# A change to a kernel

A Trainium2 kernel in raw Bass. Each change is traced through the code before it is run; then its result is given, and at the end why.

## The inputs

From the reference program:

~~~python
D_MODEL = 1024
BATCH = 1
SEQ = 1024
DEPTH = 1
HEAD_DIM = 64
N_Q_HEADS = 8
N_KV_HEADS = 2
GROUP = N_Q_HEADS // N_KV_HEADS
ATTN_WIDTH = N_Q_HEADS * HEAD_DIM
KV_WIDTH = N_KV_HEADS * HEAD_DIM
WINDOW = 128
BLOCK = 128
ROPE_THETA = 10000.0
LRU_WIDTH = D_MODEL // 2
LRU_HEADS = 8
LRU_BLOCK = LRU_WIDTH // LRU_HEADS
LRU_C = 8.0
CONV_WIDTH = 4
N_EXPERTS = 32
TOP_K = 4
D_EXPERT = D_MODEL
SWIGLU_LIMIT = 7.0
SWIGLU_ALPHA = 1.702
MOE_CHUNK = 128
NORM_EPS = 1e-6
NEG_INF = -1e30
IN_SPLITS = (ATTN_WIDTH, KV_WIDTH, KV_WIDTH, LRU_WIDTH, LRU_WIDTH, D_MODEL, D_MODEL)
IN_WIDTH = sum(IN_SPLITS)
kernel_name = "hybrid_swa_sink_rglru_moe_block"
_drawn_inputs = setup_inputs
def setup_inputs(seed: int = 0) -> dict:
    key = jax.random.key(seed)
    ks = jax.random.split(key, 24)
    f32 = jnp.float32
    nrm = lambda k, shape, scale: jax.random.normal(k, shape, f32) * scale
    a0 = jax.random.uniform(ks[9], (DEPTH, LRU_WIDTH), f32, 0.9, 0.999)
    s0 = a0 ** (1.0 / LRU_C)
    lru_lambda = jnp.log(s0) - jnp.log1p(-s0)
    return {
        "x": nrm(ks[0], (BATCH, SEQ, D_MODEL), 1.0),
        "positions": jnp.broadcast_to(jnp.arange(SEQ, dtype=jnp.int32), (BATCH, SEQ)),
        "norm_mix_g": 1.0 + nrm(ks[1], (DEPTH, D_MODEL), 0.02),
        "w_in": nrm(ks[2], (DEPTH, D_MODEL, IN_WIDTH), D_MODEL ** -0.5),
        "conv_w": nrm(ks[3], (DEPTH, CONV_WIDTH, LRU_WIDTH), CONV_WIDTH ** -0.5),
        "conv_b": nrm(ks[4], (DEPTH, LRU_WIDTH), 0.01),
        "w_rg": nrm(ks[5], (DEPTH, LRU_HEADS, LRU_BLOCK, LRU_BLOCK), LRU_BLOCK ** -0.5),
        "b_rg": nrm(ks[6], (DEPTH, LRU_WIDTH), 0.01),
        "w_ig": nrm(ks[7], (DEPTH, LRU_HEADS, LRU_BLOCK, LRU_BLOCK), LRU_BLOCK ** -0.5),
        "b_ig": nrm(ks[8], (DEPTH, LRU_WIDTH), 0.01),
        "lru_lambda": lru_lambda,
        "attn_sinks": nrm(ks[10], (DEPTH, N_Q_HEADS), 0.5),
        "w_attn_o": nrm(ks[11], (DEPTH, ATTN_WIDTH, D_MODEL), ATTN_WIDTH ** -0.5),
        "w_lru_o": nrm(ks[12], (DEPTH, LRU_WIDTH, D_MODEL), LRU_WIDTH ** -0.5),
        "w_out": nrm(ks[13], (DEPTH, D_MODEL, D_MODEL), D_MODEL ** -0.5),
        "norm_ffn_g": 1.0 + nrm(ks[14], (DEPTH, D_MODEL), 0.02),
        "w_router": nrm(ks[15], (DEPTH, D_MODEL, N_EXPERTS), D_MODEL ** -0.5),
        "b_router": nrm(ks[16], (DEPTH, N_EXPERTS), 0.01),
        "w_gate_up": nrm(ks[17], (DEPTH, N_EXPERTS, D_MODEL, 2 * D_EXPERT), D_MODEL ** -0.5),
        "b_gate_up": nrm(ks[18], (DEPTH, N_EXPERTS, 2 * D_EXPERT), 0.01),
        "w_down": nrm(ks[19], (DEPTH, N_EXPERTS, D_EXPERT, D_MODEL), D_EXPERT ** -0.5),
        "b_down": nrm(ks[20], (DEPTH, N_EXPERTS, D_MODEL), 0.01),
        "norm_final_g": 1.0 + nrm(ks[21], (D_MODEL,), 0.02),
    }
def setup_inputs(seed=0):
    import zlib
    import numpy as np
    out = dict(_drawn_inputs(seed))
    spreads = {}
    factors = {'b_rg': 22.093,
     'b_ig': 7.015,
     'attn_sinks': 8.0,
     'b_gate_up': 8.0,
     'b_down': 8.0,
     'norm_final_g': 7.556}
    for name, (base, spread) in spreads.items():
        noise = np.random.default_rng([zlib.crc32(name.encode()), seed]).standard_normal(out[name].shape)
        drawn = base * np.exp(spread * noise) if base else spread * noise
        out[name] = __import__('jax').numpy.asarray(drawn.astype(out[name].dtype))
    for name, factor in factors.items():
        out[name] = (out[name] * factor).astype(out[name].dtype)
    return out
~~~

## The kernel

This version passes the check below. Parts that the changes do not touch are left out, as marked.

~~~python
import concourse.bass as bass
from concourse import mybir
from contextlib import ExitStack
import math
SEQ, D = 1024, 1024
P = 128
NT = SEQ // P
KD = D // P
HALF = 512
N_Q, N_KV, HD = 8, 2, 64
GROUP = N_Q // N_KV
QW, KVW, LW = N_Q * HD, N_KV * HD, D // 2
LM = LW // P
CONV = 4
NE, TOPK = 32, 4
# ... lines 16 to 18 left out
NU = 6
SLOTS = 8
# ... lines 21 to 23 left out
UNIT = KD * HALF
SHIFT = 4
SUBS = 24
NBUF = 4
# ... lines 28 to 47 left out
def hybrid_decoder_block(nc, x, positions, norm_mix_g, w_in, conv_w, conv_b, w_rg, b_rg, w_ig, b_ig,
# ... lines 49 to 69 left out
    with ctx:
# ... lines 71 to 75 left out
        def sub_unit(n):
            if n < 16:
                return n // 4, 2 * (n % 4)
            return 4 + (n - 16) // 2 % 2, 4 * ((n - 16) // 4) + 2 * (n % 2)
# ... lines 80 to 94 left out
        w_hi = over("w_hi", [P, NBUF, 2 * HALF], at_ring, 2 * UNIT)
        w_lo = over("w_lo", [P, NBUF, 2 * HALF], at_ring, 3 * UNIT)
# ... lines 97 to 102 left out
        def f32r_view(name, slot_, shape):
            return nc.alloc_sbuf_tensor_at(name, [P] + shape, f32r, offset=at_ring + 4 * int(slot_ * UNIT))
# ... lines 105 to 122 left out
        merged = unit_view(region_m[:, 0:KD * SEQ], KD)
# ... lines 124 to 132 left out
        place = [ring[:, (i + SHIFT) % SLOTS * UNIT:((i + SHIFT) % SLOTS + 1) * UNIT] for i in range(NU)]
# ... lines 134 to 159 left out
        g_hi = [over(f"g_hi{n}", [P, 2 * P], at_m, 7 * SEQ + n * 2 * P)[:] for n in range(2)]
        o_hi, o_lo = pieces("o_hi", OBUF, HALF), pieces("o_lo", OBUF, HALF)
        ow_hi = pieces("ow_hi", 2 * GROUP, P)
        bstage = half_slot(4, 2)[:, 0:3 * D]
# ... lines 164 to 170 stand in the diff
        h2T, gffn = take(D), take(D)
        logit = take(NT * NE).rearrange("p (t e) -> p t e", t=NT)
# ... lines 173 to 191 left out
        mask_b = scratch(NE * NT // 2).bitcast(bf16).rearrange("p (t e) -> p t e", t=NT)
        oh4 = scratch(NT * TOPK * NE).rearrange("p (t k e) -> p t k e", t=NT, k=TOPK)
        at_slot = scratch(NT * NE).rearrange("p (t e) -> p t e", t=NT)
# ... lines 195 to 207 left out
        ones_b, tri_b = sb("ones_b", [P, P], bf16), sb("tri_b", [P, P], bf16)
        iota_e = sb("iota_e", [P, NE])
# ... lines 210 to 229 left out
        psum = ctx.enter_context(nc.psum_tensor("psum", [P, 8 * HALF], f32))
        def bank(n, count=1):
            return psum[:, n * HALF:(n + count) * HALF]
# ... lines 233 to 251 left out
        gate_mm, sgate_done, merged_done = (sem(n) for n in ("gate_mm", "sgate_done", "merged_done"))
        gate_hi, gate_lo, o_hi_done, o_lo_done, ow_hi_done, o_mm = (
            sem(n) for n in ("gate_hi", "gate_lo", "o_hi_done", "o_lo_done", "ow_hi_done", "o_mm"))
        wo_hi_done, wo_lo_done, m_hi_done, m_lo_done = (sem(n) for n in ("wo_hi_done", "wo_lo_done", "m_hi_done", "m_lo_done"))
        columns_done, columns_mm = sem("columns_done"), sem("columns_mm")
        bias_in, bias_done, filled = sem("bias_in"), sem("bias_done"), sem("filled")
        wo_mm, x2_done, h2_done, h2T_mm, h2T_done, logit_mm, logit_done = (
            sem(n) for n in ("wo_mm", "x2_done", "h2_done", "h2T_mm", "h2T_done", "logit_mm", "logit_done"))
        xb_in, acc_out, h2_out = ([sem(f"{n}{q}") for q in range(2)] for n in ("xb_in", "acc_out", "h2_out"))
        gffn_in = sem("gffn_in")
        gexp_in, gexp_done, mask_done, rank_mm, slot_done, entry_built, scattered, count_mm, table_done = (
            sem(n) for n in ("gexp_in", "gexp_done", "mask_done", "rank_mm", "slot_done", "entry_built", "scattered",
                             "count_mm", "table_done"))
        w_arrived = [sem(f"w_arrived{i}") for i in range(NU)]
        first_built, first_meta = sem("first_built"), sem("first_meta")
        rank_read, rowsT_mm, rowsT_done, meta_in, tmeta_in, add_at_done = (
            sem(n) for n in ("rank_read", "rowsT_mm", "rowsT_done", "meta_in", "tmeta_in", "add_at_done"))
        rows_in, trows_in = sem("rows_in"), sem("trows_in")
        hi_done, lo_done, sub_mm, rows_lo_done, act_lo_done = (
            sem(n) for n in ("hi_done", "lo_done", "sub_mm", "rows_lo_done", "act_lo_done"))
# ... lines 272 to 292 left out
        def _(sp):
# ... lines 294 to 331 left out
            for j in range(2, KD):
                sp.wait_ge(gate_mm, KD * (j - 1))
                gates(j)
            sp.wait_ge(gate_mm, KD * KD - KD // 2)
            sp.dma_start(wo_sb[0], w_out_v[:, :, 0:HALF]).then_inc(wo_in[0], 16)
            sp.wait_ge(gate_mm, KD * KD)
            sp.dma_start(wo_sb[1], w_out_v[:, :, HALF:D]).then_inc(wo_in[1], 16)
            sp.wait_ge(o_mm, 16 * KD)
            def unit(i, e):
                col = (0, D, HALF, D + HALF, 0, HALF)[i]
                src = wgu_v if i < 4 else wdn_v
                s_ = src[:, e, :, col:col + HALF] if isinstance(e, int) else (
                    src[:, ds(e, 1), :, col:col + HALF].rearrange("p a k n -> p (a k) n"))
                sp.dma_start(wu[i], s_).then_inc(w_arrived[i], 16)
            sp.wait_ge(xb_in[0], 16)
# ... lines 347 to 352 stand in the diff
                sp.wait_ge(acc_out[q], 16 * (NT // 2))
                sp.wait_ge(h2_out[q], 16 * (NT // 2))
            for i in range(2):
                unit(i, 0)
            sp.wait_ge(rows_in, 16)
# ... lines 358 to 388 left out
        def _(pe):
            mm = nc.tensor.matmul
# ... lines 391 to 403 left out
            def branch(n):
# ... lines 405 to 408 left out
                if kind in ("r", "i"):
                    if kind == "r" and th == 0:
                        pe.wait_ge(conv_done, m + 1)
                    mm(bank(4 + n % 4), bd[:, "ri".index(kind), m, :], xc[:, m, toks], start=True, stop=True).then_inc(branch_mm, 1)
# ... lines 413 to 432 left out
            def project_kv(b, ks):
                if b >= 1 and ks[0] == 0:
                    pe.wait_ge(rope_k_done, b)
                    pe.wait_ge(v_done, b)
                toks = slice(b * P, (b + 1) * P)
                for k in ks:
                    if b == 0:
                        pe.wait_ge(in_lo_done, 2 * KD + k + 1)
                    h_, l_ = hT_hi[:, k, toks], hT_lo[:, k, toks]
                    last = three(bank(1)[:, 0:2 * KVW], h_, l_, wkv_hi[:, k, :], wkv_lo[:, k, :], k == 0, k == KD - 1)
                if ks[-1] == KD - 1:
                    last.then_inc(kv_mm, 1)
# ... lines 445 to 466 left out
            def scores(b):
                pe.wait_ge(qkT_done, 2 * (b + 1))
                if b >= 1:
                    pe.wait_ge(score_read, 2 * b)
                if b >= 2:
                    pe.wait_ge(oT_done, b - 1)
                keys = [(0, 2, b % 4)] if b % 4 < 3 else [(0, 1, 3), (1, 1, 0)]
                for h in range(GROUP):
                    for at_, width, slot_ in keys:
                        for g in range(N_KV):
                            rows = slice(64 * g, 64 * g + 64)
                            c = h * 2 * P + at_ * P
                            last = mm(bank(2 + 2 * g, 2)[:, c:c + width * P], qT[rows, h, :],
                                      kT[rows, slot_ * P:(slot_ + width) * P], start=True, stop=True)
                last.then_inc(score_mm, 1)
# ... lines 482 to 509 left out
            def gate_piece(n):
# ... lines 511 to 516 left out
                for q in range(2):
                    if j >= 1 and k == 0:
                        pe.wait_ge(sgate_done, 4 * j - 2 + 2 * q)
                    cols = slice(q * P, (q + 1) * P)
                    for th in range(2):
                        mm(gate_bank(th, q), hi[:, cols], hT_hi[:, k, th * HALF:(th + 1) * HALF], start=first, stop=False)
                    for th in range(2):
                        mm(gate_bank(th, q), hi[:, cols], hT_lo[:, k, th * HALF:(th + 1) * HALF], start=False, stop=False)
                    for th in range(2):
                        last = mm(gate_bank(th, q), lo[:, cols], hT_hi[:, k, th * HALF:(th + 1) * HALF], start=False, stop=final)
# ... lines 527 to 532 stand in the diff
                project_q(s, range(4, 6))
                if s >= 2:
# ... lines 535 to 549 stand in the diff
            gate_piece(1)
            gate_piece(2)
# ... lines 552 to 560 left out
            def out_pieces(j, lo_, hi_):
                for p_ in range(16 * j + lo_, 16 * j + hi_):
# ... lines 563 to 566 left out
                    if p_ == 16 * j and j >= 1:
                        pe.wait_ge(merged_done, 2 * j)
                    pe.wait_ge(o_lo_done, p_ + 1)
# ... lines 570 to 572 left out
            for j in range(KD):
# ... lines 574 to 577 left out
                done = LEAD
                for k in range(KD):
# ... lines 580 to 586 stand in the diff
                    pe.wait_ge(h2T_done, 2 * t - 1)
                for k in range(KD):
                    last = tr(bank(4, 2)[:, k * P:(k + 1) * P], h2[t % 2][:, k * P:(k + 1) * P], ident[:])
                last.then_inc(h2T_mm, 1)
            def router_mm(t):
# ... lines 592 to 594 left out
                for k in range(KD):
                    q = k % QUART
                    last = mm(bank(6)[NE * q:NE * (q + 1), 0:P], wrt[:, k, :], h2T[:, k * P:(k + 1) * P],
                              start=(k < QUART), stop=(k >= QUART))
                last.then_inc(logit_mm, 1)
            def router_sum(t):
                pe.wait_ge(h2T_done, 2 * t + 2)
# ... lines 602 to 630 stand in the diff
                if 2 <= t < NT + 2:
                    router_sum(t - 2)
# ... lines 633 to 647 left out
            def rows_turn():
                for k in range(KD):
                    last = tr(bank(6, 2)[:, k * P:(k + 1) * P], rows_g[:, k * P:(k + 1) * P], ident[:])
                last.then_inc(rowsT_mm, 1)
            pe.sem_inc(sub_mm, NBUF)
            pe.sem_inc(tgate_mm)
# ... lines 654 to 665 stand in the diff
            BIAS_COL = (0, D, HALF, D + HALF, 2 * D, 2 * D + HALF)
            with pe.Fori(0, MAXS // GROUP_STEPS) as group:
                with pe.If(group * GROUP_STEPS < total):
                    with pe.Fori(0, GROUP_STEPS) as nth:
                        j = group * (GROUP_STEPS) + nth
                        with pe.If(j < total):
# ... lines 672 to 675 left out
                            def piece(n):
                                i, k0 = sub_unit(n)
# ... lines 678 to 681 left out
                                pe.wait_ge(hi_done, j * SUBS + n + 1)
                                for q in range(2):
                                    ks = slice((k0 + q) * P, (k0 + q + 1) * P)
# ... lines 685 to 687 left out
                                pe.wait_ge(lo_done, j * SUBS + n + 1)
# ... lines 689 to 705 left out
                            for n in range(SUBS):
# ... lines 707 to 722 left out
                                if n == NEXT_ROWS_AT:
                                    with pe.If(more > 0):
                                        wait_reg(pe, rows_in, j * 16 + 32)
# ... lines 726 to 750 left out
        def _(act):
# ... lines 752 to 809 left out
            for m in range(LM):
                act.wait_ge(om_done, m + 1)
                act.activation(xr[:, m, 3:3 + SEQ], xr[:, m, 3:3 + SEQ], ACT.Sqrt, scale=-1.0).then_inc(sqrt_done, 1)
# ... lines 813 to 824 left out
            def gate_high(n):
# ... lines 826 to 828 left out
                if n >= 2:
                    act.wait_ge(gate_mm, n - 1)
                act.activation(g_hi[n % 2], g_sb[j % 2][:, k, :], ACT.Copy, scale=gmix[:, k:k + 1]).then_inc(gate_hi, 1)
            def qkT_out(b):
# ... lines 833 to 835 left out
                act.activation(qT, bank(6), ACT.Copy).then_inc(qkT_done, 1)
                act.activation(kT[:, (b + 1) % 4 * P:((b + 1) % 4 + 1) * P], bank(7)[:, 0:P], ACT.Copy).then_inc(qkT_done, 1)
            def pT_out(b, g):
# ... lines 839 to 841 left out
                act.activation(pT[g], bank(6, 2), ACT.Copy).then_inc(pT_done, 1)
# ... lines 843 to 850 left out
            def oT_out(b):
# ... lines 852 to 854 left out
                act.activation(oT[:, :, b * P:(b + 1) * P], value_bank(b).rearrange("p (h q) -> p h q", h=GROUP),
                               ACT.Copy).then_inc(oT_done, 1)
# ... lines 857 to 878 left out
            def weight_high(r):
# ... lines 880 to 884 left out
                act.activation(ow_hi[r % 8], (wao_sb, wlo_sb)[q][:, k, j * P:(j + 1) * P], ACT.Copy).then_inc(ow_hi_done, 1)
            def out_high(p_):
                r, th = p_ // 2, p_ % 2
                k, q = r // 2 % 4, r % 2
                if p_ == 0:
                    act.wait_ge(oT_done, NT)
                if p_ >= OBUF:
                    act.wait_ge(o_mm, p_ - OBUF + 1)
                act.activation(o_hi[p_ % OBUF], (oT, lruT)[q][:, k, th * HALF:(th + 1) * HALF], ACT.Copy).then_inc(o_hi_done, 1)
            def sigmoids(j):
                act.wait_ge(gate_mm, KD * (j + 1))
                if j >= 1:
                    act.wait_ge(merged_done, 2 * j)
                for q in range(2):
                    for th in range(2):
# ... lines 900 to 905 stand in the diff
            for r in range(1, 8):
                weight_high(r)
            for p_ in range(OBUF):
                out_high(p_)
            for j in range(KD):
                last = j == KD - 1
                if not last:
# ... lines 913 to 919 stand in the diff
                for p_ in range(4, 7):
                    out_high(16 * j + p_)
# ... lines 922 to 931 left out
            def h2T_out(t):
# ... lines 933 to 935 left out
                act.activation(h2T, bank(4, 2), ACT.Copy).then_inc(h2T_done, 1)
            def part_out(t):
                act.wait_ge(logit_mm, 2 * t + 1)
                act.activation(part, bank(6)[:, 0:P], ACT.Copy).then_inc(h2T_done, 1)
            def wo_high(q):
                half = q // 4
                if q % 4 == 0:
                    act.wait_ge(wo_in[half], 16)
                    act.wait_ge(gate_mm, (KD * KD - KD // 2, KD * KD)[half])
                cols = slice((q % 4) * D, (q % 4 + 1) * D)
# ... lines 946 to 963 stand in the diff
                if t >= 2:
                    part_out(t - 2)
                act.wait_ge(x2_done, t + 1)
# ... lines 967 to 969 left out
                act.activation(h2[t % 2], xb[t % 2], ACT.Square, accum_out=ssq[:, 1, t:t + 1]).then_inc(ssq_done, 1)
                act.wait_ge(ssq_done, NT + t + 1)
                act.activation(rms[:, 1, t:t + 1], ssq[:, 1, t:t + 1], ACT.Sqrt, bias=eps[:], scale=1.0 / D).then_inc(rms_done, 1)
                if t + 2 < NT:
# ... lines 974 to 986 stand in the diff
            def rowsT_out():
                act.activation(rows_hi[:], bank(6, 2), ACT.Copy).then_inc(rowsT_done, 1)
            def high(n, j):
                i, k0 = sub_unit(n)
                if k0 == 0:
                    wait_reg(act, w_arrived[i], j * 16 + 16)
                act.wait_ge(sub_mm, j * SUBS + n + 1)
                act.activation(w_hi[:, n % NBUF, :], place[i][:, k0 * HALF:(k0 + 2) * HALF], ACT.Copy).then_inc(hi_done, 1)
# ... lines 995 to 1003 left out
            with act.Fori(0, MAXS // GROUP_STEPS) as group:
                with act.If(group * GROUP_STEPS < total):
                    with act.Fori(0, GROUP_STEPS // 2) as nth:
                        pair = group * (GROUP_STEPS // 2) + nth
                        for u in range(2):
                            j = pair * 2 + u
                            with act.If(j < total):
# ... lines 1011 to 1014 left out
                                def actT_out(half):
                                    act.wait_ge(actT_mm, j * 2 + half + 1)
                                    act.activation(act_hi[:, half * HALF:(half + 1) * HALF], bank(2 * half), ACT.Copy).then_inc(actT_done, 1)
# ... lines 1018 to 1021 left out
                                for n in range(NBUF, SUBS):
# ... lines 1023 to 1031 left out
                                    if n == 17:
                                        with act.If(tail > 0):
                                            wait_reg(act, trowsT_mm, before + 1)
                                            act.activation(rowsT_tail, bank(7)[:, 0:KD * TAIL], ACT.Copy).then_inc(trowsT_done, 1)
# ... lines 1036 to 1039 left out
                                with act.If(tail > 0):
                                    wait_reg(act, tactT_mm, before + 1)
                                    act.activation(actT_tail, bank(3)[:, 0:2 * P], ACT.Copy).then_inc(tactT_done, 1)
# ... lines 1043 to 1067 left out
        def _(pool):
# ... lines 1069 to 1097 left out
            g.memset(ones_b[:], 1.0).then_inc(small_built, 1)
# ... lines 1099 to 1124 left out
            pool.wait_ge(merged_done, 2 * KD)
            g.dma_start(gffn, norm_ffn_g[0][None, :].to_broadcast([P, D])).then_inc(gffn_in, 16)
            for t in range(2):
                g.dma_start(xb[t], x_t[t]).then_inc(xb_in[t], 16)
# ... lines 1129 to 1134 left out
            def scatter(t):
                pool.wait_ge(slot_done, t + 1)
                for k in range(TOPK):
                    g.indirect_dma_start(out=slot_tab, out_offset=bass.IndirectOffsetOnAxis(ap=slot_i[:, t, k:k + 1], axis=0),
                                         in_=entry[:, t, k, :], in_offset=None, bounds_check=NE * SEQ - 1,
                                         oob_is_err=False).then_inc(scattered, 16)
            pool.wait_ge(entry_built, 3)
            pool.wait_ge(filled, 16 * (NE * SEQ // (P * FILL)))
            for t in range(NT):
                pool.wait_ge(x2_done, t + 1)
                g.dma_start(acc_t[t], xb[t % 2]).then_inc(acc_out[t % 2], 16)
                pool.wait_ge(h2_done, t + 1)
                g.dma_start(h2_t[t], h2[t % 2]).then_inc(h2_out[t % 2], 16)
# ... lines 1148 to 1156 stand in the diff
            chunks = slot_tab[0:NE * SEQ].rearrange("(c s) w -> c s w", s=P)
            quarters = slot_tab[P:].rearrange("(c s) w -> c s w", s=TAIL)
            def gather(u):
                g.indirect_dma_start(out=rows_g, out_offset=None, in_=h2_rows,
                                     in_offset=bass.IndirectOffsetOnAxis(ap=meta[:, u, 0:1], axis=0),
                                     bounds_check=SEQ - 1, oob_is_err=False).then_inc(rows_in, 16)
            def tail_rows(u, e, c):
                for q in range(QUART):
                    g.dma_start(meta_t[TAIL * q:TAIL * (q + 1), u, :],
                                quarters[ds(e * (SEQ // TAIL) + c * QUART, 1)].rearrange("a s w -> (a s) w")).then_inc(tmeta_in, 16)
            def tail_gather(u, nth):
                wait_reg(pool, tmeta_in, nth * (16 * QUART) + 16 * QUART)
                g.tensor_tensor(out=add_at[:, u:u + 1], in0=meta_t[:, u, 2:3], in1=quart[:], op=ALU.add).then_inc(add_at_done, 1)
                g.indirect_dma_start(out=rows_tg[0:TAIL], out_offset=None, in_=h2_rows,
                                     in_offset=bass.IndirectOffsetOnAxis(ap=meta_t[0:TAIL, u, 0:1], axis=0),
# ... lines 1172 to 1177 stand in the diff
            for half in (slice(0, HALF), slice(HALF, 3 * QC), slice(3 * QC, D)):
                signal = tadded if half.start == 3 * QC else added
# ... lines 1180 to 1187 left out
            with pool.Fori(0, MAXS // GROUP_STEPS) as group:
                with pool.If(group * GROUP_STEPS < total):
                    with pool.Fori(0, GROUP_STEPS // 2) as nth:
                        pair = group * (GROUP_STEPS // 2) + nth
                        for u in range(2):
                            j = pair * 2 + u
                            with pool.If(j < total):
# ... lines 1195 to 1198 left out
                                with pool.If(more > 0):
                                    g.dma_start(meta[:, 1 - u, :], chunks[ds(e_next * (SEQ // P) + c_next, 1)].rearrange("a s w -> (a s) w")).then_inc(meta_in, 16)
# ... lines 1201 to 1211 left out
                                g.indirect_dma_start(out=acc_rows, out_offset=bass.IndirectOffsetOnAxis(ap=meta[:, u, 0:1], axis=0),
                                                     in_=yrow[u], in_offset=None, bounds_check=SEQ - 1, oob_is_err=False,
                                                     compute_op=ALU.add).then_inc(added, 16)
                                with pool.If(tail > 0):
                                    wait_reg(pool, add_at_done, before + 1)
                                    wait_reg(pool, ty_done, before + 2)
                                    g.indirect_dma_start(out=acc_rows.rearrange("t (q c) -> (t q) c", q=QUART),
                                                         out_offset=bass.IndirectOffsetOnAxis(ap=add_at[:, u:u + 1], axis=0),
                                                         in_=yrow_t, in_offset=None, bounds_check=SEQ * QUART - 1, oob_is_err=False,
                                                         compute_op=ALU.add).then_inc(tadded, 16)
# ... lines 1222 to 1224 left out
        def _(dve):
# ... lines 1226 to 1238 left out
            def hT_low(t):
                dve.wait_ge(hT_hi_done, t + 1)
                v.tensor_tensor(out=hT_lo[:, :, t * P:(t + 1) * P], in0=bank(2 * (t % 2), 2).rearrange("p (k n) -> p k n", k=KD),
                                in1=hT_hi[:, :, t * P:(t + 1) * P].bitcast(f32), op=ALU.subtract).then_inc(hT_lo_done, 1)
            in_at = [0]
            def in_low(dst, src, hi):
                for k in range(KD):
                    in_at[0] += 1
                    dve.wait_ge(in_hi_done, in_at[0])
                    v.scalar_tensor_tensor(out=dst[:, k, :], in0=src[:, k, :], scalar=gmix[:, k:k + 1], in1=hi[:, k, :].bitcast(f32),
                                           op0=ALU.mult, op1=ALU.subtract).then_inc(in_lo_done, 1)
# ... lines 1250 to 1311 left out
            for m in range(LM):
# ... lines 1313 to 1316 left out
                v.scalar_tensor_tensor(out=xr[:, m, 3:3 + SEQ], in0=a2, scalar=1.0, in1=xr[:, m, 3:3 + SEQ],
                                       op0=ALU.add, op1=ALU.mult).then_inc(om_done, 1)
            for m in range(LM):
                dve.wait_ge(sqrt_done, m + 1)
                then(v.tensor_tensor(out=xr[:, m, 3:3 + SEQ], in0=xr[:, m, 3:3 + SEQ], in1=igate[:, m, :], op=ALU.mult))
                v.tensor_tensor_scan(igate[:, m, :], xc[:, m, :], xr[:, m, 3:3 + SEQ], 0.0, ALU.mult, ALU.add).then_inc(scan_done, 1)
# ... lines 1323 to 1329 left out
            def rope(b, heads, mm_done, rope_done):
# ... lines 1331 to 1343 left out
                v.tensor_tensor(out=qk[:, heads, 32:64], in0=pa, in1=pb, op=ALU.add).then_inc(rope_done, 1)
            def rope_q(b):
                rope(b, slice(0, N_Q), q_mm, rope_q_done)
            def rope_kv(b):
                rope(b, slice(N_Q, N_Q + N_KV), kv_mm, rope_k_done)
                v.tensor_copy(vrow[:, (b + 1) % 4, :], bank(1)[:, KVW:2 * KVW]).then_inc(v_done, 1)
            def score_scale(b, g):
# ... lines 1351 to 1353 left out
                v.scalar_tensor_tensor(out=prob_of(b, g), in0=bank(2 + 2 * g, 2).rearrange("p (h k) -> p h k", h=GROUP),
                                       scalar=HD ** -0.5, in1=bc((mask[:] if b else mask_first)[:, None, :], [P, GROUP, 2 * P]),
                                       op0=ALU.mult, op1=ALU.add).then_inc(score_read, 1)
            def score_max(b, g):
# ... lines 1358 to 1362 left out
                v.tensor_tensor(out=esink[:, hs], in0=sink[:, hs], in1=negm[:, hs], op=ALU.add).then_inc(negm_done, 1)
# ... lines 1364 to 1370 left out
            def gate_low(n):
                j, k = n // KD, n % KD
                dve.wait_ge(gate_hi, n + 1)
                v.scalar_tensor_tensor(out=g_lo[j % 2][:, k, :], in0=g_sb[j % 2][:, k, :], scalar=gmix[:, k:k + 1],
                                       in1=g_hi[n % 2].bitcast(f32), op0=ALU.mult, op1=ALU.subtract).then_inc(gate_lo, 1)
            def wo_low(q):
                half, cols = q // 4, slice((q % 4) * D, (q % 4 + 1) * D)
                dve.wait_ge(wo_hi_done, q + 1)
                v.tensor_tensor(out=wo_lo[half][:, cols], in0=wo_sb[half].rearrange("p k n -> p (k n)")[:, cols],
                                in1=wo_hi[half][:, cols].bitcast(f32), op=ALU.subtract).then_inc(wo_lo_done, 1)
# ... lines 1381 to 1386 left out
            def out_low(p_):
                r, th = p_ // 2, p_ % 2
                k, q = r // 2 % 4, r % 2
                dve.wait_ge(o_hi_done, p_ + 1)
                v.tensor_tensor(out=o_lo[p_ % OBUF], in0=(oT, lruT)[q][:, k, th * HALF:(th + 1) * HALF],
                                in1=o_hi[p_ % OBUF].bitcast(f32), op=ALU.subtract).then_inc(o_lo_done, 1)
            def bias_part(j):
                if j == 0:
                    dve.wait_ge(bias_in, 96)
                    then(v.tensor_scalar(bstage[0:96, D:2 * D], bstage[0:96, D:2 * D], 1.0, None, ALU.add))
                    then(v.tensor_copy(bias3[0:96, :], bstage[0:96, :]))
                if j in (1, 2):
                    cols = slice(3 * HALF * (j - 1), 3 * HALF * j)
                    then(v.tensor_tensor(out=bstage[0:96, cols], in0=bstage[0:96, cols], in1=bias3[0:96, cols], op=ALU.subtract))
                if j in (3, 4):
                    rows = slice(32 * (j - 2), 32 * (j - 1))
                    then(v.tensor_copy(bias3[rows, :], bstage[rows, :]))
                if j in (5, 6):
                    cols = slice(3 * HALF * (j - 5), 3 * HALF * (j - 4))
                    v.tensor_tensor(out=bstage[64:96, cols], in0=bstage[64:96, cols], in1=bias3[64:96, cols],
                                    op=ALU.subtract).then_inc(bias_done, 1)
            rope_kv(0)
# ... lines 1409 to 1414 stand in the diff
                    rope_q(s)
                score_scale(b, 0)
                score_scale(b, 1)
                if s == NT:
# ... lines 1419 to 1425 stand in the diff
                    gate_low(2)
                normalise(b, 0)
# ... lines 1428 to 1433 left out
            def merge(j, th):
                dve.wait_ge(o_mm, 16 * j + 12 + th + 1)
                dve.wait_ge(sgate_done, 4 * j + 4)
                mg = merged[:, j, th * HALF:(th + 1) * HALF]
                v.tensor_tensor(out=mg, in0=sgate[th][0], in1=bank((6 + 2 * th) % 8), op=ALU.mult)
# ... lines 1439 to 1444 stand in the diff
            for r in range(1, 8):
                weight_low(r)
            for p_ in range(OBUF):
                out_low(p_)
            for j in range(KD):
                last = j == KD - 1
                if not last:
# ... lines 1452 to 1463 stand in the diff
                    out_low(16 * j + p_)
                weight_low(8 * (j + 1))
# ... lines 1466 to 1478 left out
            def top(t):
                dve.wait_ge(logit_mm, 2 * t + 2)
                v.tensor_tensor(out=logit[:, t, :], in0=bank(6)[:, P:P + NE], in1=brt[:], op=ALU.add).then_inc(logit_done, 1)
                dve.wait_ge(logit_done, t + 1)
                then(v.max(top_v[:, t, :], logit[:, t, :]))
                v.tensor_tensor(out=gate4[:, t, :], in0=top_v[:, t, 0:TOPK], in1=bc(top_v[:, t, 0:1], [P, TOPK]),
                                op=ALU.subtract).then_inc(gexp_in, 1)
                then(v.max_index(top_i[:, t, :], top_v[:, t, :], logit[:, t, :]))
                then(v.tensor_copy(top_f[:, t, :], top_i[:, t, :]))
                then(v.tensor_tensor(out=oh4[:, t], in0=bc(iota_e[:, None, :], [P, TOPK, NE]),
                                     in1=bc(top_f[:, t, 0:TOPK, None], [P, TOPK, NE]), op=ALU.is_equal))
                with nc.allow_low_precision(reason="zeros and ones"):
                    v.tensor_reduce(out=mask_b[:, t, :], in_=oh4[:, t].rearrange("p k e -> p e k"), axis=AX,
                                    op=ALU.max).then_inc(mask_done, 1)
            def place_rows(t):
                dve.wait_ge(gexp_done, t + 1)
                then(v.reciprocal(gsum[:, t:t + 1], gsum[:, t:t + 1]))
                if t == 0:
# ... lines 1497 to 1503 stand in the diff
                then(v.tensor_reduce(out=slot_f[:, t, :], in_=oh4[:, t], axis=AX, op=ALU.add))
                v.tensor_copy(slot_i[:, t, :], slot_f[:, t, :]).then_inc(slot_done, 1)
            def first_rows(lo, hi):
                ts = slice(lo, hi)
                n = hi - lo
                v.tensor_reduce(out=first_at[:, ts], in_=slot_f[:, ts, :], axis=AX, op=ALU.min)
                then(v.scalar_tensor_tensor(out=first_w[:, ts, :], in0=slot_f[:, ts, :], scalar=float(SEQ),
                                            in1=entry[:, ts, :, 1].bitcast(f32), op0=ALU.is_lt, op1=ALU.mult))
                v.tensor_reduce(out=first_row[:, ts, 1:2], in_=first_w[:, ts, :], axis=AX, op=ALU.add)
# ... lines 1513 to 1530 stand in the diff
                v.scalar_tensor_tensor(out=h2[t % 2], in0=xb[t % 2], scalar=rinv[:, 1, t:t + 1], in1=gffn,
                                       op0=ALU.mult, op1=ALU.mult).then_inc(h2_done, 1)
                if t + 2 < NT:
# ... lines 1534 to 1548 stand in the diff
            first_rows(NT - 2, NT)
            dve.wait_ge(count_mm, 2)
            v.tensor_scalar(meta[:, 0, 0:1], bank(5)[:, 0:1], float(FAR), None, ALU.add)
# ... lines 1552 to 1571 left out
            then(v.tensor_reduce(out=tab_c[:, 2:3], in_=begun, axis=AX, op=ALU.add))
            then(v.scalar_tensor_tensor(out=tab_c[:, 2:3], in0=tab_c[:, 1:2], scalar=-float(P), in1=tab_c[:, 2:3],
                                        op0=ALU.mult, op1=ALU.add))
            then(v.tensor_scalar(oh_c[:, 0:1], tab_c[:, 2:3], float(P), None, ALU.is_gt))
            then(v.scalar_tensor_tensor(out=tab_c[:, 2:3], in0=tab_c[:, 2:3], scalar=float(P + TAIL), in1=oh_c[:, 0:1],
# ... lines 1577 to 1582 stand in the diff
            later, now = slice(1, NJ), slice(0, MAXS + 1)
            then(v.memset(zero, 0.0))
            then(v.tensor_tensor_scan(upto, short, zero, 0.0, ALU.add, ALU.add))
            then(v.tensor_tensor(out=upto, in0=upto, in1=short, op=ALU.subtract))
# ... lines 1587 to 1589 left out
            for part, unit_ in ((short, 65536.0), (expert, 131072.0)):
                then(v.scalar_tensor_tensor(out=word[:, now], in0=part[:, later], scalar=unit_, in1=word[:, now],
                                            op0=ALU.mult, op1=ALU.add))
            then(v.tensor_copy(ends[:], cinc[:, NE - 1:NE]))
            v.tensor_copy(step_table[0:1], word).then_inc(table_done, 1)
            dve.wait_ge(table_done, 1)
# ... lines 1596 to 1613 stand in the diff
                    with dve.Fori(0, GROUP_STEPS // 2) as nth:
                        pair = group * (GROUP_STEPS // 2) + nth
                        for u in range(2):
                            j = pair * 2 + u
                            with dve.If(j < total):
# ... lines 1619 to 1636 left out
                                def actT_low(half):
                                    dve.wait_ge(actT_done, j * 2 + half + 1)
                                    v.tensor_tensor(out=act_lo[:, half * HALF:(half + 1) * HALF], in0=bank(2 * half),
                                                    in1=act_hi[:, half * HALF:(half + 1) * HALF].bitcast(f32),
                                                    op=ALU.subtract).then_inc(act_lo_done, 1)
# ... lines 1642 to 1657 left out
                                with dve.If(more > 0):
                                    dve.wait_ge(rowsT_done, j + 2)
                                    rows_low()
                                    dve.wait_ge(sub_mm, j * SUBS + NBUF + TAIL_ACT_AT + 1)
# ... lines 1662 to 1686 left out
    half = HD // 2
# ... lines 1688 to 1695 left out
~~~

## The check

Each version is built for the chip and then run in the instruction-level simulator with its race detector on. The run must end, and the outputs must be finite and agree with the reference within bounds. A version can fail by a data race, a semaphore race, a deadlock, NaN or inf, wrong values, a read of memory that it has not written, or a refusal by the build. The simulator fills memory that was never written with NaN and refuses most reads of bytes that still belong to an earlier tile.

## Change 1, to the kernel above

~~~diff
--- before.py
+++ after.py
@@ -164,7 +164,12 @@
         wo_lo = [over(f"wo_lo{q}", [P, UNIT], at_ring, (4 + q) * UNIT) for q in range(2)]
         wo_hi = [over(f"wo_hi{q}", [P, UNIT], at_ring, (6 + q) * UNIT) for q in range(2)]
         m_hi = [over(f"m_hi{q}", [P, KD, P], at_s, 1536 + q * D) for q in range(2)]
+        m_first = f32r_view("m_first", 1, [KD, P])
         m_lo = over("m_lo", [P, KD, SEQ], at_m, 0)
+        def high_of(t):
+            return m_first if t == 0 else m_hi[t % 2]
+        def out_banks(t):
+            return 2 * ((t + 1) % 2)
         at[0] = 0
         xb = [take(D), take(D)]
         h2 = [take(D), take(D)]
@@ -347,6 +352,7 @@
             sp.wait_ge(xb_in[1], 16)
             sp.wait_ge(gffn_in, 16)
             unit(4, 0)
+            sp.wait_ge(wo_mm, 1)
             unit(5, 0)
             sp.wait_ge(wo_mm, NT)
             for q in range(2):
@@ -527,6 +533,7 @@
                 last.then_inc(gate_mm, 1)
             project_kv(0, range(KD))
             project_q(0, range(KD))
+            project_kv(1, range(KD))
             for s in range(1, NT):
                 project_q(s, range(0, 4))
                 turn_qk(s - 1)
@@ -535,15 +542,14 @@
                     turn_prob(s - 2, 0)
                 project_q(s, range(6, KD))
                 scores(s - 1)
-                project_kv(s, range(0, 4))
                 if s >= 2:
+                    project_kv(s, range(0, 4))
                     turn_prob(s - 2, 1)
-                project_kv(s, range(4, KD))
-                if s >= 2:
+                    project_kv(s, range(4, KD))
                     values(s - 2)
             turn_qk(NT - 1)
+            scores(NT - 1)
             turn_prob(NT - 2, 0)
-            scores(NT - 1)
             turn_prob(NT - 2, 1)
             gate_piece(0)
             values(NT - 2)
@@ -580,7 +586,7 @@
                     gate_piece((j + 1) * KD + k)
                     out_pieces(j, done, done + PER_GATE[k])
                     done += PER_GATE[k]
-            pe.wait_ge(merged_done, 2 * KD)
+            pe.wait_ge(sgate_done, 4 * KD)
             def router_T(t):
                 pe.wait_ge(h2_done, t + 1)
                 if t >= 1:
@@ -602,29 +608,33 @@
                 mm(bank(6)[:, P:P + NE], part, eq[:], start=True, stop=True).then_inc(logit_mm, 1)
             def rank(t):
                 pe.wait_ge(mask_done, t + 1)
-                if t >= 1:
-                    pe.wait_ge(rank_read, t)
+                if t >= 2:
+                    pe.wait_ge(rank_read, t - 1)
                 for s in range(t + 1):
-                    last = mm(bank(7)[:, 0:NE], (tri_b if s == t else ones_b)[:], mask_b[:, s, :],
+                    last = mm(bank(7)[:, NE * (t % 2):NE * (t % 2 + 1)], (tri_b if s == t else ones_b)[:], mask_b[:, s, :],
                               start=(s == 0), stop=(s == t))
                 last.then_inc(rank_mm, 1)
             for t in range(NT + 3):
                 if t < NT:
                     if t >= 2:
                         pe.wait_ge(x2_done, t - 1)
-                    pe.wait_ge(m_lo_done, t + 1)
+                    if t == 1:
+                        pe.wait_ge(merged_done, 2 * KD)
+                    pe.wait_ge(m_lo_done, t + 2 if t else 1)
                     for half in range(2):
                         if half == 1 and t >= 2:
                             router_mm(t - 2)
                         for k in range(KD):
                             if t == 0 and k % 2 == 0:
                                 pe.wait_ge(wo_lo_done, half * 4 + k // 2 + 1)
+                            if t == 0 and half == 0 and k == KD - 1:
+                                pe.wait_ge(m_lo_done, 2)
                             left = m_lo[:, k, t * P:(t + 1) * P]
                             right = slice(k * HALF, (k + 1) * HALF)
-                            acc = bank(2 * (t % 2) + half)
-                            mm(acc, m_hi[t % 2][:, k, :], wo_hi[half][:, right], start=(k == 0), stop=False)
+                            acc = bank(out_banks(t) + half)
+                            mm(acc, high_of(t)[:, k, :], wo_hi[half][:, right], start=(k == 0), stop=False)
                             mm(acc, left, wo_hi[half][:, right], start=False, stop=False)
-                            last = mm(acc, m_hi[t % 2][:, k, :], wo_lo[half][:, right], start=False, stop=(k == KD - 1))
+                            last = mm(acc, high_of(t)[:, k, :], wo_lo[half][:, right], start=False, stop=(k == KD - 1))
                     last.then_inc(wo_mm, 1)
                 if NT <= t < NT + 2:
                     router_mm(t - 2)
@@ -654,12 +664,12 @@
             pe.sem_inc(tup_mm)
             pe.sem_inc(tdown_mm)
             pe.wait_ge(slot_done, NT)
-            pe.wait_ge(rows_in, 16)
-            rows_turn()
             pe.wait_ge(columns_done, 1)
             for q in range(4):
                 last = tr(bank(0)[0:1, q * P:(q + 1) * P], tab_c[:, q:q + 1], ident[:])
             last.then_inc(columns_mm, 1)
+            pe.wait_ge(rows_in, 16)
+            rows_turn()
             pe.wait_ge(table_done, 1)
             total = pe.value_load(ends[0:1, 0:1], min_val=1, max_val=MAXS)
             pe.wait_ge(bias_done, 3)
@@ -900,6 +910,10 @@
                         act.activation(sgate[th][q], bank(2 + 2 * th + q), ACT.Sigmoid).then_inc(sgate_done, 1)
                         if q == 0 and th == 0:
                             out_high(16 * j + 3)
+            def merged_high_first(ks):
+                act.wait_ge(gate_mm, KD * KD)
+                act.wait_ge(merged_done, 2 * KD - 2 if ks.start == 0 else 2 * KD - 1)
+                act.activation(m_first[:, ks, :], merged[:, ks, 0:P], ACT.Copy).then_inc(m_hi_done, 1)
             gate_high(6)
             weight_high(0)
             gate_high(7)
@@ -913,7 +927,10 @@
                     gate_high((j + 1) * KD)
                 sigmoids(j)
                 if last:
-                    for p_ in range(4, 16):
+                    out_high(16 * j + 4)
+                    out_high(16 * j + 5)
+                    merged_high_first(slice(0, KD - 1))
+                    for p_ in range(6, 16):
                         out_high(16 * j + p_)
                     break
                 gate_high((j + 1) * KD + 1)
@@ -946,18 +963,20 @@
                 act.activation(wo_hi[half][:, cols], wo_sb[half].rearrange("p k n -> p (k n)")[:, cols],
                                ACT.Copy).then_inc(wo_hi_done, 1)
             def merged_high(t):
-                if t % 4 == 0:
-                    act.wait_ge(merged_done, 2 * KD - 1 + t // 4)
-                if t >= 2:
+                if t == 1:
+                    act.wait_ge(o_lo_done, 16 * KD)
+                if t == 4:
+                    act.wait_ge(merged_done, 2 * KD)
+                if t >= 3:
                     act.wait_ge(wo_mm, t - 1)
                 act.activation(m_hi[t % 2][:], merged[:, :, t * P:(t + 1) * P], ACT.Copy).then_inc(m_hi_done, 1)
             def gate_exp(t):
                 act.wait_ge(gexp_in, t + 1)
                 act.activation(gate4[:, t, :], gate4[:, t, :], ACT.Exp, accum_out=gsum[:, t:t + 1]).then_inc(gexp_done, 1)
-            wo_high(0)
-            wo_high(1)
-            merged_high(0)
-            for q in range(2, 8):
+            for q in range(4):
+                wo_high(q)
+            merged_high_first(slice(KD - 1, KD))
+            for q in range(4, 8):
                 wo_high(q)
             merged_high(1)
             for t in range(NT):
@@ -974,13 +993,15 @@
                     merged_high(t + 2)
                 if t >= 1:
                     h2T_out(t - 1)
-                if t >= 3:
+                if 3 <= t < NT - 2:
                     gate_exp(t - 3)
             part_out(NT - 2)
+            for t in range(NT - 5, NT - 2):
+                gate_exp(t)
             h2T_out(NT - 1)
             part_out(NT - 1)
-            for t in range(NT - 3, NT):
-                gate_exp(t)
+            gate_exp(NT - 2)
+            gate_exp(NT - 1)
             act.wait_ge(bias_done, 2)
             act.activation(bias3[64:96, :], bstage[64:96, :], ACT.Copy).then_inc(bias_done, 1)
             act.wait_ge(bias_done, 3)
@@ -1148,9 +1169,10 @@
                 if t + 2 < NT:
                     pool.wait_ge(acc_out[t % 2], 16 * (t // 2 + 1))
                     g.dma_start(xb[t % 2], x_t[t + 2]).then_inc(xb_in[t % 2], 16)
-                if t >= 3:
+                if 3 <= t < NT - 2:
                     scatter(t - 3)
-            scatter(NT - 3)
+            scatter(NT - 5)
+            scatter(NT - 4)
             for q in range(2):
                 pool.wait_ge(acc_out[q], 16 * (NT // 2))
                 pool.wait_ge(h2_out[q], 16 * (NT // 2))
@@ -1172,6 +1194,7 @@
                                      bounds_check=SEQ - 1, oob_is_err=False).then_inc(trows_in, 16)
             pool.wait_ge(first_meta, 1)
             gather(0)
+            scatter(NT - 3)
             scatter(NT - 2)
             scatter(NT - 1)
             pool.wait_ge(scattered, 16 * NT * TOPK)
@@ -1409,6 +1432,7 @@
             rope_q(0)
             lru_out(0)
             lru_out(1)
+            rope_kv(1)
             for s in range(1, NT + 1):
                 b = s - 1
                 if s < NT:
@@ -1419,7 +1443,7 @@
                     gate_low(0)
                     gate_low(1)
                 score_max(b, 0)
-                if s < NT:
+                if 2 <= s < NT:
                     rope_kv(s)
                 score_max(b, 1)
                 if s == NT:
@@ -1439,6 +1463,10 @@
                 dve.wait_ge(o_mm, 16 * j + 14 + th + 1)
                 then(v.tensor_tensor(out=sgate[th][1], in0=sgate[th][1], in1=bank((7 + 2 * th) % 8), op=ALU.mult))
                 v.tensor_tensor(out=mg, in0=mg, in1=sgate[th][1], op=ALU.add).then_inc(merged_done, 1)
+            def merged_low_first(ks):
+                dve.wait_ge(m_hi_done, 1 if ks.start == 0 else 2)
+                v.tensor_tensor(out=m_lo[:, ks, 0:P], in0=merged[:, ks, 0:P], in1=m_first[:, ks, :].bitcast(f32),
+                                op=ALU.subtract).then_inc(m_lo_done, 1)
             gate_low(6)
             weight_low(0)
             gate_low(7)
@@ -1452,12 +1480,17 @@
                     gate_low((j + 1) * KD)
                 out_low(16 * j + 3)
                 if last:
-                    for p_ in range(4, 16):
+                    out_low(16 * j + 4)
+                    out_low(16 * j + 5)
+                    merged_low_first(slice(0, KD - 1))
+                    for p_ in range(6, 16):
                         out_low(16 * j + p_)
                     wo_low(0)
                     wo_low(1)
                     merge(j, 0)
-                    merge(j, 1)
+                    merged_low_first(slice(KD - 1, KD))
+                    wo_low(2)
+                    wo_low(3)
                     break
                 gate_low((j + 1) * KD + 1)
                 for p_ in range(4, 7):
@@ -1497,7 +1530,8 @@
                     dve.wait_ge(entry_built, 3)
                 v.tensor_tensor(out=entry[:, t, :, 1].bitcast(f32), in0=gate4[:, t, :], in1=bc(gsum[:, t:t + 1], [P, TOPK]), op=ALU.mult)
                 dve.wait_ge(rank_mm, t + 1)
-                v.scalar_tensor_tensor(out=at_slot[:, t, :], in0=iota_e[:], scalar=float(SEQ), in1=bank(7)[:, 0:NE],
+                v.scalar_tensor_tensor(out=at_slot[:, t, :], in0=iota_e[:], scalar=float(SEQ),
+                                       in1=bank(7)[:, NE * (t % 2):NE * (t % 2 + 1)],
                                        op0=ALU.mult, op1=ALU.add).then_inc(rank_read, 1)
                 dve.wait_ge(rank_read, t + 1)
                 then(v.tensor_tensor(out=oh4[:, t], in0=oh4[:, t], in1=bc(at_slot[:, t, None, :], [P, TOPK, NE]), op=ALU.mult))
@@ -1513,18 +1547,18 @@
                 v.tensor_tensor(out=first_hot[:, ts, :], in0=bc(iota_s[:, None, :], [P, n, P]),
                                 in1=bc(first_at[:, ts, None], [P, n, P]), op=ALU.is_equal).then_inc(first_built, 1)
             def merged_low(t):
-                dve.wait_ge(m_hi_done, t + 1)
+                dve.wait_ge(m_hi_done, t + 2)
                 v.tensor_tensor(out=m_lo[:, :, t * P:(t + 1) * P], in0=merged[:, :, t * P:(t + 1) * P],
                                 in1=m_hi[t % 2][:].bitcast(f32), op=ALU.subtract).then_inc(m_lo_done, 1)
-            merged_low(0)
-            for q in range(2, 8):
+            for q in range(4, 8):
                 wo_low(q)
+            merge(KD - 1, 1)
             merged_low(1)
             dve.wait_ge(gffn_in, 16)
             for t in range(NT):
                 dve.wait_ge(wo_mm, t + 1)
                 dve.wait_ge(xb_in[t % 2], 16 * (t // 2 + 1))
-                v.tensor_tensor(out=xb[t % 2], in0=bank(2 * (t % 2), 2), in1=xb[t % 2], op=ALU.add).then_inc(x2_done, 1)
+                v.tensor_tensor(out=xb[t % 2], in0=bank(out_banks(t), 2), in1=xb[t % 2], op=ALU.add).then_inc(x2_done, 1)
                 dve.wait_ge(rms_done, NT + t + 1)
                 v.reciprocal(rinv[:, 1, t:t + 1], rms[:, 1, t:t + 1]).then_inc(rinv_done, 1)
                 dve.wait_ge(rinv_done, NT + t + 1)
@@ -1534,15 +1568,16 @@
                     merged_low(t + 2)
                 if t >= 2:
                     top(t - 2)
-                if t >= 3:
+                if 3 <= t < NT - 2:
                     place_rows(t - 3)
-                if t >= 1:
-                    bias_part(t - 1)
+                if t < NT - 1:
+                    bias_part(t)
             top(NT - 2)
-            place_rows(NT - 3)
+            for t in range(NT - 5, NT - 2):
+                place_rows(t)
+            top(NT - 1)
             v.tensor_scalar(first_row[:, :, 0], iota_t[:], iota_p, float(-FAR), ALU.add, ALU.add)
             first_rows(0, NT - 2)
-            top(NT - 1)
             place_rows(NT - 2)
             place_rows(NT - 1)
             dve.wait_ge(slot_done, NT)
@@ -1577,6 +1612,12 @@
                                         op0=ALU.is_le, op1=ALU.mult))
             then(v.tensor_tensor(out=tab_c[:, 3:4], in0=cinc[:, NE - 1:NE], in1=iota_p, op=ALU.subtract))
             v.tensor_scalar(tab_c[:, 3:4], tab_c[:, 3:4], 2.0, None, ALU.is_ge).then_inc(columns_done, 1)
+            def low(n, j):
+                i, k0 = sub_unit(n)
+                dve.wait_ge(hi_done, j * SUBS + n + 1)
+                v.tensor_tensor(out=w_lo[:, n % NBUF, :], in0=place[i][:, k0 * HALF:(k0 + 2) * HALF],
+                                in1=w_hi[:, n % NBUF, :].bitcast(f32), op=ALU.subtract).then_inc(lo_done, 1)
+            low(0, 0)
             dve.wait_ge(columns_mm, 1)
             then(v.tensor_copy(tab_f[:, 0:4, :], bank(0)[0:1, 0:4 * P].rearrange("p (q j) -> p q j", q=4)[:, :, 0:NJ]))
             expert, chunk, short, again, zero, upto, word = (tab_f[:, q, :] for q in range(7))
@@ -1596,18 +1637,13 @@
             total = dve.value_load(ends[0:1, 0:1], min_val=1, max_val=MAXS)
             def selector(e):
                 v.tensor_copy(sel_cur[0:96, :], eq[0:96, ds(e, 1)].to_broadcast([96, P])).then_inc(sel_ready, 1)
-            def low(n, j):
-                i, k0 = sub_unit(n)
-                dve.wait_ge(hi_done, j * SUBS + n + 1)
-                v.tensor_tensor(out=w_lo[:, n % NBUF, :], in0=place[i][:, k0 * HALF:(k0 + 2) * HALF],
-                                in1=w_hi[:, n % NBUF, :].bitcast(f32), op=ALU.subtract).then_inc(lo_done, 1)
             def rows_low():
                 v.tensor_tensor(out=rows_lo[:], in0=bank(6, 2), in1=rows_hi[:].bitcast(f32),
                                 op=ALU.subtract).then_inc(rows_lo_done, 1)
             selector(0)
             dve.wait_ge(rowsT_done, 1)
             rows_low()
-            for n in range(NBUF):
+            for n in range(1, NBUF):
                 low(n, 0)
             with dve.Fori(0, MAXS // GROUP_STEPS) as group:
                 with dve.If(group * GROUP_STEPS < total):
~~~

### Trace

1. The diff, hunk by hunk.
- Views: `m_first` (f32r, 1024 elements, 4 KiB, ring slot 1); `high_of`; `out_banks`.
- SP: `unit(5, 0)` gains `wo_mm >= 1`.
- PE attention: `project_kv(1)` moves before the loop; `scores(NT - 1)` moves before `turn_prob(NT - 2, 0)`.
- PE output: the `merged_done` gate becomes `sgate_done`; `rank` alternates 32 columns of bank 7; `m_lo_done` counts shift; `rows_turn` moves after the column transposes.
- ACT: `merged_high_first` in two parts; `wo_high` and `gate_exp` reordered.
- Pool: scatters 3 to 7 move.
- DVE: `rope_kv(1)` early; `merged_low_first`; `merge(KD - 1, 1)` later; `place_rows`, `bias_part` and `top` reordered; `low(0, 0)` early.

2. Slot 1 for `m_first`. `place[5]` is slot (5+4)%8 = 1, and `place[4]` is slot 0. Could unit 5's DMA overwrite `m_first` while PE reads it? SP now waits `wo_mm` 1, which the last t=0 matmul raises. The DVE read ends before `m_lo_done` 2, which PE waits for inside t=0. That closes the later side. On the earlier side, the write waits for `gate_mm` 64 and `merged_done` 14. The lines that name slot 1's earlier tenant are left out. The `gate_mm` wait fits gate operands there, but this stays partly unseen.

3. The two parts of t=0. Part one reads `merged[:, 0:7, 0:P]` after `merged_done` 14, which is merges 0 to 6. Part two reads row 7 after 15, which is `merge(7, 0)`. `m_lo` starts at `at_m`, 0, the same bytes as `merged`, so the subtraction is in place. DVE waits `m_hi_done` 1 and then 2 before each, so no byte is lost before ACT has copied it. PE waits `m_lo_done` 1 for k=0..6 and 2 at k=7, before both `high_of(0)` and `left`. For t=1 it waits 3, and `merged_low(1)` is the third increment. At t=7 the value is 9, and there are two plus seven. The counts agree.

4. Deadlock around the last merge. DVE order is `out_low` 116, 117, first low, `out_low` 118..127, `wo_low` 0, 1, `merge(7,0)`, second low, `wo_low` 2..7, `merge(7,1)`. ACT order is `out_high` 116, 117, first high, the remaining `out_high`, `wo_high` 0..3, second high, `wo_high` 4..7, `merged_high(1)`. The first high needs merges of j=6, already issued. `merge(7,0)` needs `o_mm` 125, and `merge(7,1)` needs 128; all output pieces precede the t=0 projection on PE. PE at k=4 waits `wo_lo_done` 3, which follows the second low. No cycle.

5. Banks of the projection. t=0 uses banks 2 and 3, t=1 uses 0 and 1. Banks 2 to 5 hold the last gates, read by `sigmoids`, so `sgate_done` 32 frees them. `merge(7, th)` reads 6 and 7, then 0 and 1; PE waits `merged_done` 16 before t=1. For t>=2, `x2_done` t-1 frees the pair. Closed.

6. `m_hi` reuse. `m_hi[0]` is first used at t=2, so it needs no `wo_mm`. t=3 reuses slot 1 after `wo_mm` 2, which is t=1. t=4 waits 3. `merged_high(1)` reads columns below 512 and row 7 is covered by the earlier wait for 15; t=4 waits 16. The new `o_lo_done` 128 covers readers that `merge(7,0)` used to cover. Closed.

7. `rope_kv(1)` early. `project_kv(1)` waits `rope_k_done` 1 and `v_done` 1, so bank 1 is drained. `rope_kv(1)` writes the key heads of `qk`, and `turn_qk(0)` is issued after `project_kv(1)`. Formerly `kv_mm` 2 came after `turn_qk(0)` on PE; that implied order is gone. Is there a wait on the transpose, or a second `qk` buffer? The body of `rope` is left out, so this stays open. A wait there would not deadlock: `turn_qk(0)` needs block 0's rotations, not block 1's. `vrow` and `kT` use distinct slots of four.

8. `scores(7)` early. It needs `qkT_done` 16, `score_read` 14 and `oT_done` 6; all come from the s=7 turn or before. `values(6)` already followed it. Closed.

9. The rank columns. `rank(t)` waits `rank_read` t-1, so columns of t-2 have been read. Deadlock: with the rank turn in a left-out line, t-3 per turn fits the `NT + 3` loop. Then rank 4 comes at PE turn 7 and needs `rank_read` 3, from `place_rows(2)` in DVE turn 5. Rank 5 at turn 8 needs `place_rows(3)`, which follows `top(6)`; `router_sum(6)` appears earlier in PE turn 8. No cycle. `gate_exp(3..5)` follow `part_out(6)`, which needs only `router_mm(6)`.

10. Same bank, different columns: may `rank(t)` write bank 7 while DVE reads the columns of t-1? `mask_done` of t precedes `place_rows(t-1)` on DVE, so no semaphore excludes it. The Trainium skill's PSUM page says guarding goes by bank and quadrant, and that disjoint columns collide. Times: rank 5 starts when `rank_read` 4 fires, and is six 32-column matmuls. DVE must then run a multiply, a reduce, a copy, a reciprocal and a weight multiply before its next read of bank 7. Rank 1 comes a turn later than read 0. Rank 7 waits `top(7)`, and `first_rows` stands between it and read 6. Overlap is therefore unlikely in time, though not ordered. Bytes do not overlap, and a start flag clears bits of a finished group only. This is a hardware hazard and a real risk if the detector is bank-wide.

11. `low(0, 0)` early. It needs `hi_done` 1, and ACT's `high(0, 0)` needs `sub_mm` (raised by PE before `slot_done`) and unit 0. `columns_done` is raised before it, so PE can transpose and then `rows_turn`. A cycle would need ACT to wait for `table_done` before `high(0, 0)`; the ACT lines are left out. The remaining lows start at 1, so `lo_done` is counted once per piece.

12. Scatters. All eight run once, before the `scattered` wait for 16*8*4. `gather(0)` waits `first_meta` and needs no scatter. `bias_part` still runs 0 to 6; its `bias_in` DMA is issued in left-out lines.

13. Weighing. No printed line shows a certain fault. The riskiest access is the t=0 projection on `m_first`, closed by `m_lo_done` 2 at k=7 and `wo_mm` 1 on SP. Remaining risks, in order met: `qk` at `rope_kv(1)` and the bank 7 sharing, both races; then a wait cycle at `low(0, 0)`. The forecast is a pass with a race as the main alternative.

Verdict before the run: it passes the check (chance of passing: 64 in 100).

### Result

The version failed with a data race.

~~~text
PsumBankConflict: PSUM bank conflict (core 0): PE WRITE(psum) and the earlier DVE READ(psum) both use PSUM bank 7, partitions 0-31, and nothing orders them: the earlier instruction is DVE instruction #716 and engine PE is only synchronized with DVE instructions through #713.
Prior Instruction I-8038 : DVE TensorScalarPtr wait:S[rank_mm]>=1 out=[dt.float32@ring_set+14648:[[32768, 128], [1, 32]]] in=[dt.float32@iota_e_set:[[32, 128], [1, 32]], 1024, dt.float32@psum_set+3584:[[4096, 128], [1, 32]]] op0=AluOpType.mult reverse0=False op1=AluOpType.add reverse1=False apply_transpose=False is_tensor_scalar_addr=False is_scalar_tensor_tensor=True is_tensor_tensor_scan=False negate_second_output=False  update:S[rank_read]++1
Current Instruction I-3416 :  PE Matmult wait:S[mask_done]>=2 out=[dt.float32@psum_set+3616:[[4096, 128], [1, 32]]] in=[dt.bfloat16@ring_set+26992:[[65536, 128], [1, 32]], dt.bfloat16@ones_b_set:[[128, 128], [1, 128]]] start_tensor_calc=True stop_tensor_calc=False tile_size=(128, 128) tile_position=(0, 0) 
~~~

## Trying a fix

Step 10 found it: I-3416, `rank(1)` at `mask_done` 2, writes bank 7 beside I-8038, the `place_rows(0)` read raising `rank_read`. `rank(t)` must wait `rank_read` t. Rank 4, likely in turn 7, then needs `place_rows(3)` and `gate_exp(3)` undeferred, as `top(6)` needs turn 8.

~~~diff
--- before.py
+++ after.py
@@ -609,6 +609,6 @@
             def rank(t):
                 pe.wait_ge(mask_done, t + 1)
-                if t >= 2:
-                    pe.wait_ge(rank_read, t - 1)
+                if t >= 1:
+                    pe.wait_ge(rank_read, t)
                 for s in range(t + 1):
                     last = mm(bank(7)[:, NE * (t % 2):NE * (t % 2 + 1)], (tri_b if s == t else ones_b)[:], mask_b[:, s, :],
@@ -994,8 +994,8 @@
                 if t >= 1:
                     h2T_out(t - 1)
-                if 3 <= t < NT - 2:
+                if 3 <= t < NT - 1:
                     gate_exp(t - 3)
             part_out(NT - 2)
-            for t in range(NT - 5, NT - 2):
+            for t in range(NT - 4, NT - 2):
                 gate_exp(t)
             h2T_out(NT - 1)
@@ -1569,10 +1569,10 @@
                 if t >= 2:
                     top(t - 2)
-                if 3 <= t < NT - 2:
+                if 3 <= t < NT - 1:
                     place_rows(t - 3)
                 if t < NT - 1:
                     bias_part(t)
             top(NT - 2)
-            for t in range(NT - 5, NT - 2):
+            for t in range(NT - 4, NT - 2):
                 place_rows(t)
             top(NT - 1)
~~~

Every rank now follows the previous read of its bank. Rank 4 gets `rank_read` 4 from DVE turn 6; rank 5 gets 5 after `top(6)`, whose `router_sum(6)` precedes it in turn 8. Ranks 6 and 7 follow likewise, and each exponential and placement still runs once. The risk is the position of `rank` in left-out lines, which could close a wait cycle, or a later race in the reordered tail or at `low(0, 0)`. A pass is the likelier outcome. Chance of passing: 77 in 100.

The patched version passed the check.

The pass confirms that `rank_read` t orders each rank after the previous read, without a deadlock. That is a cure, not run on a chip. It gives up a rank's overlap with that read, and the deferral of `gate_exp(3)` and `place_rows(3)`; the column alternation stays, no longer needed. "`rank(t)` must wait `rank_read` t" is too strong: neighbouring ranks in separate banks would also meet the rule, though the printed lines of this loop use banks 0 to 6 for other work, which would have to be ordered against a rank put there. The turns of `rank` rest on left-out lines.

## Why change 1 failed

The rule goes by bank, not by bytes: PE and DVE accesses to one bank and quadrant need an order even where their columns differ. Before the change, `pe.wait_ge(rank_read, t)` for every t from 1 gave it. The Trainium skill's PSUM page states the chip's side: such accesses at the same time raise `PSUM_COLLISION`, disjoint columns included, and colliding reads mostly return wrong data. The missing order is therefore a hazard on a chip; the runs do not show whether the two would meet in time.

The trace in hindsight. Step 10 found the place and the rule: "no semaphore excludes it" and "not ordered". It then weighed durations, "Overlap is therefore unlikely in time", and left open whether the detector works by bank. The check fails a version by a data race, which is a matter of order, so durations could not settle it. Step 10's "Rank 1 comes a turn later than read 0" is no order either: `rank(1)` needs only `mask_done` 2, from `top(1)`, which DVE issues just before `place_rows(0)` in the same turn. Step 13 then said "No printed line shows a certain fault" and named `m_first` as the riskiest access, though step 10 had already found no order on bank 7.

Step 9 checked the changed wait for equal columns and deadlock only. It did not ask what the old wait would meet under the new order: `place_rows(3)` follows `top(6)` there, which is why the patched version also moves it back into the loop.

Three smaller slips did not decide the result. Step 1's "scatters 3 to 7 move" should be 3 to 5, since 6 and 7 stay after `gather(0)`. Step 4's `o_mm` 125 is only the first wait of `merge(7,0)`, whose second is 127. Step 8's "all come from the s=7 turn or before" is false of `qkT_done` 16, which follows `turn_qk(NT - 1)` after the loop.

To carry over. When a change double-buffers PSUM by columns inside one bank and relaxes the writer's wait for the reader, require an order by semaphores, direct or through a chain, between the matmul and the other half's read wherever they share a quadrant, since two engines conflict by bank and quadrant, and estimated durations do not order them.
